# A change to a kernel

A Trainium2 kernel in raw Bass. Each change is traced through the code before it is run; then its result is given, and at the end why.

## The inputs

From the reference program:

~~~python
D_MODEL = 2048
BATCH = 1
SEQ = 256
DEPTH = 2
GRID_W = 64
CTX_LEN = 256
HD = 64
H_A = 8
D_A = H_A * HD
H_B = 12
HKV_B = 4
D_B = H_B * HD
KV_B = HKV_B * HD
H_C = 6
NOPE_C = 128
ROPE_DIM = 64
QK_C = NOPE_C + ROPE_DIM
V_C = 128
D_C = H_C * V_C
Q_LORA = 768
KV_LORA = 512
D_MIX = D_A + D_B + D_C
N_IN = 3 * D_A + D_B + 2 * KV_B + Q_LORA + KV_LORA + ROPE_DIM + D_MIX
NA_ROWS = 8
NA_COLS = 16
SW_WINDOW = 128
SW_BLOCK = 128
Q_BLOCK = 128
ROPE_BASE = 10000.0
ADA_SCALE = 0.5
EPS = 1e-6
NEG_INF = -1e30
DEPTH_2 = 1
MEM_LEN = 256
SG_CHUNK = 128
SG_GROUPS = 8
SG_WIDTH = D_MODEL // 2
SG_GROUP_DIM = SG_WIDTH // SG_GROUPS
GLA_HEADS = 4
GLA_DK = D_MODEL // 2
GLA_DV = D_MODEL
GLA_HEAD_K = GLA_DK // GLA_HEADS
GLA_HEAD_V = GLA_DV // GLA_HEADS
GLA_GATE_RANK = 16
GLA_TAU = 16.0
GLA_CHUNK = 64
GLA_LOG_DECAY_MIN = -1.0
XA_HEADS = 4
XA_HEAD_DIM = 128
XA_WIDTH = XA_HEADS * XA_HEAD_DIM
D_FF = 5632
CONV_WIDTH = 3
_drawn_inputs = setup_inputs
def setup_inputs(seed=0):
    out = dict(first_inputs(seed))
    for name, value in second_inputs(seed + 1).items():
        if name != "x":
            out[name + "_2"] = value
    return out
def setup_inputs(seed=0):
    import zlib
    import numpy as np
    out = dict(_drawn_inputs(seed))
    spreads = {}
    factors = {'norm_w': 8.0,
     'b_ada': 8.0,
     'qn_a': 8.0,
     'kn_a': 8.0,
     'rpb_a': 8.0,
     'qn_b': 8.0,
     'kn_b': 8.0,
     'sink_b': 8.0,
     'qa_norm': 8.0,
     'kva_norm': 8.0,
     'w_qb': 2.855,
     'qn_c': 8.0,
     'kn_c': 8.0,
     'sg_ln_b_2': 64.0,
     'ffn_conv_b_2': 31.608,
     'pre_norm_mix_2': 7.51,
     'sg_ln_g_2': 8.0,
     'sg_b_2': 8.0,
     'gla_w_gate2_2': 8.0,
     'gla_b_gate_2': 24.45,
     'gla_norm_g_2': 8.0,
     'post_norm_mix_2': 8.0,
     'pre_norm_xa_2': 8.0,
     'mem_norm_g_2': 8.0,
     'post_norm_xa_2': 8.0,
     'pre_norm_ffn_2': 8.0,
     'post_norm_ffn_2': 8.0}
    for name, (base, spread) in spreads.items():
        noise = np.random.default_rng([zlib.crc32(name.encode()), seed]).standard_normal(out[name].shape)
        drawn = base * np.exp(spread * noise) if base else spread * noise
        out[name] = __import__('jax').numpy.asarray(drawn.astype(out[name].dtype))
    for name, factor in factors.items():
        out[name] = (out[name] * factor).astype(out[name].dtype)
    return out
~~~

## The kernel

This version passes the check below. Parts that the changes do not touch are left out, as marked.

~~~python
from contextlib import ExitStack
import concourse.bass as bass
from concourse import mybir
F32 = mybir.dt.float32
F32R = mybir.dt.float32r
I32 = mybir.dt.int32
ACT = mybir.ActivationFunctionType
ALU = mybir.AluOpType
AX_X = mybir.AxisListType.X
P = 128
D = 2048
KT = D // P
# ... lines 13 to 15 left out
HD = 64
H_A, H_B, HKV_B, H_C = 8, 12, 4, 6
# ... lines 18 to 24 left out
SC64 = HD ** -0.5
# ... lines 26 to 36 left out
C_ID, C_FLIP, C_COS, C_SIN, C_MA, C_MB, C_TRI, C_BLK, C_SGM = (
# ... lines 38 to 56 left out
class Link:
# ... lines 58 to 63 left out
    def flat(self):
        self.n, self.k = self.n + self.k, 0
    def begin(self, i, start, per):
        self.off = i * per - start * per
    def end(self, iters, per):
        assert self.k == per, (self.k, per)
        self.n, self.k, self.off = self.n + iters * per, 0, 0
def run(eng, n, body, peel=0, link=None, per=0):
    def one(i):
        if link:
            link.flat()
        body(i)
        if link:
            link.flat()
    first, peel = (peel, peel) if peel >= 0 else (0, -peel)
    for i in range(min(first, n)):
        one(i)
    left = n - peel
    if left == 1:
        one(peel)
    elif left > 1:
        if link:
            link.flat()
        with eng.Fori(peel, n) as i:
            if link:
                link.begin(i, peel, per)
            body(i)
        if link:
            link.end(left, per)
def build(nc, A, out, xs):
    ds = bass.ds
    ctx = ExitStack()
    with ctx:
# ... lines 97 to 107 left out
        CN = place("consts", C_N)
        VT = place("vec_t", 116)
        BAT = place("b_ada_t", 96)
        HG = place("head_gain", 16)
        SCT = place("silu_c_t", 32).rearrange("p (s k) -> p k s", s=2)
        SC4 = place("silu_c_split", 64, F32R).rearrange("p (k x) -> p k x", k=KT)
        ADA = place("ada_t", LAYERS * 96).rearrange("p (l f s) -> p l f s", l=LAYERS, s=2)
        AMUL = place("norm_mul", 32).rearrange("p (s k) -> p s k", s=2)
# ... lines 116 to 122 left out
        RI = place("head_rinv", 4 * 35).rearrange("p (t n) -> p t n", t=4)
        SQC = place("c_sums", 8).rearrange("p (t n) -> p t n", t=4)
        RC = place("c_rinv", 8).rearrange("p (t n) -> p t n", t=4)
        NM = place("neg_max", 2)
        SUM = place("exp_sum", 2)
# ... lines 128 to 137 left out
        F = place("f_arena", 24832)
# ... lines 139 to 159 left out
        STQ = F[:, E0 + 6144:E0 + 6656].rearrange("p (t n) -> p t n", t=4)
        STK = F[:, E0 + 6656:E0 + 7168].rearrange("p (t n) -> p t n", t=4)
        QTA, KTA = F[:, E0 + 7168:E0 + 7680], F[:, E0 + 7680:E0 + 8192]
        STB = F[:, E0:E0 + 2048].rearrange("p (j t n) -> p j t n", j=4, t=4)
# ... lines 164 to 177 left out
        ident = CN[:, C_ID:C_ID + P]
        ones = F[:, E0 + 1024:E0 + 1024 + P]
        PS = ctx.enter_context(nc.psum_tensor("ps", [P, 8, NB], F32))
# ... lines 181 to 190 left out
        acc_done, acc_free = sem("acc_done"), sem("acc_free")
# ... lines 192 to 212 left out
        for l in range(LAYERS):
# ... lines 214 to 220 left out
            phase(f"c{l}", H_C, blk("P", A["w_qb"][l], 3, 2, 0, QK_C) + blk("P", A["w_kvb"][l], 2, 2, 0, 2 * NOPE))
# ... lines 222 to 259 left out
        SQ1 = [32 + sum(W1T[:b]) for b in range(9)]
        acc("win0", [4] * 8)
        acc("kpe0", [1])
        acc("c0", [4] * H_C)
# ... lines 264 to 267 left out
        acc("c1", [4] * H_C)
# ... lines 269 to 276 left out
        def acc_at(name, b, per=1, sub=0):
            if isinstance(b, int):
                return AC[name][b * per + sub]
            f1, d1, p1 = AC[name][per + sub]
            f2, d2, p2 = AC[name][2 * per + sub] if 2 * per + sub < len(AC[name]) else (None,) * 3
# ... lines 282 to 284 left out
        def need_free(st, ti):
            f, _, (pf, pt) = st
            if isinstance(pf, int) and pf + pt == 0:
# ... lines 288 to 316 left out
        UN, un = {}, [0]
        def units(name, n):
            UN[name] = un[0]
            un[0] += n
        for l in range(LAYERS):
# ... lines 322 to 324 left out
            units(f"c{l}", H_C * T)
# ... lines 326 to 333 left out
        stage_ready, qk_tr, qk_ready = sem("stage_ready"), sem("qk_tr"), sem("qk_ready")
        s_done, max_ready, exp_done = sem("s_done"), sem("max_ready"), sem("exp_done")
        t_done, pt_ready, o_done, o_evac = sem("t_done"), sem("pt_ready"), sem("o_done"), sem("o_evac")
# ... lines 337 to 389 left out
        CVT = F[:, 7168:7520].rearrange("p (w f) -> p w f", w=4)
# ... lines 391 to 395 left out
        def _(sp):
            for name in order:
                ph = PH[name]
                def body(i, ph=ph):
                    for j, (kind, kts, cols, src) in enumerate(ph.src):
# ... lines 401 to 411 left out
                        elif isinstance(i, int) and i == 0:
# ... lines 413 to 424 left out
                run(sp, ph.iters, body, peel=1)
# ... lines 426 to 503 left out
        def act_hi(act, ph, i, j):
# ... lines 505 to 507 left out
            if not (isinstance(s, int) and s < SPLIT_SLOTS):
# ... lines 509 to 550 left out
        def pe_ada(pe, ph, i, j, ci, n):
            pe.wait_ge(lo_ready, ph.s(i, j) + 1)
            if ci == 0 and not (isinstance(n, int) and n == 0):
# ... lines 554 to 569 left out
        def dve_ada_bias(dve, l, b, n):
            dve.wait_ge(ada_tr, n + 1)
            bias = BAT[:, ds(48 * l + 4 * b, 4)].unsqueeze(2).broadcast_to([P, 4, 2])
            nc.vector.tensor_tensor(ADA[:, l, ds(4 * b, 4), :], ADAP, bias, ALU.add).then_inc(ada_free, 1)
# ... lines 574 to 582 left out
        def pe_units(pe, nb, US, S, V, vdim, PB, PT):
            n = len(US)
            for k in range(n + 2):
# ... lines 586 to 589 left out
                if 1 <= k <= n:
                    u = k - 1
                    pe.wait_ge(exp_done, nb + u + 1)
                    if u:
                        pe.wait_ge(pt_ready, nb + u)
                    for q in range(len(US[u][1])):
                        tr = nc.tensor.transpose(PS[:, 6, q * P:q * P + P], PB[:, u % 2, q * P:q * P + P], ident)
                    tr.then_inc(t_done, 1)
                if k >= 2:
                    u = k - 2
                    pe.wait_ge(pt_ready, nb + u + 1)
                    if u:
                        pe.wait_ge(o_evac, nb + u)
                    kts = US[u][1]
                    for q, kt in enumerate(kts):
                        mm = nc.tensor.matmul(PS[:, 7, 0:vdim], PT[:, u % 2, q * P:q * P + P], V(u, kt),
                                              start=(q == 0), stop=(q == len(kts) - 1))
                    mm.then_inc(o_done, 1)
        def act_units(act, nb, US, PB, PT, sink=None):
            n = len(US)
            for k in range(n + 1):
                if k < n:
                    w = len(US[k][1]) * P
                    act.wait_ge(max_ready, nb + k + 1)
                    ins = nc.scalar.activation(PB[:, k % 2, 0:w], PS[:, 4 + k % 2, 0:w], ACT.Exp,
                                               bias=NM[:, k % 2:k % 2 + 1], accum_out=SUM[:, k % 2:k % 2 + 1])
                    if sink is not None:
                        ins = nc.scalar.activation(ES[:, k % 2:k % 2 + 1], sink(k), ACT.Exp, bias=NM[:, k % 2:k % 2 + 1])
                    ins.then_inc(exp_done, 1)
                if k >= 1:
                    u = k - 1
# ... lines 621 to 629 stand in the diff
                    b = bias(k) if bias else None
                    if b is not None:
                        sl, ap = b
                        L(nc.vector.tensor_tensor(PS[:, 4 + k % 2, sl], PS[:, 4 + k % 2, sl], ap, ALU.add))
                    mx = nc.vector.tensor_reduce(NM[:, k % 2:k % 2 + 1], PS[:, 4 + k % 2, 0:w], AX_X, ALU.max, negate=True)
                    if nsink is not None:
                        L(mx)
                        mx = nc.vector.tensor_tensor(NM[:, k % 2:k % 2 + 1], NM[:, k % 2:k % 2 + 1], nsink(k), ALU.min)
                    mx.then_inc(max_ready, 1)
                if 1 <= k <= n:
                    u = k - 1
                    q = u % 2
                    dve.wait_ge(exp_done, nb + u + 1)
                    if nsink is not None:
                        L(nc.vector.tensor_tensor(SUM[:, q:q + 1], SUM[:, q:q + 1], ES[:, q:q + 1], ALU.add))
                    L(nc.vector.reciprocal(RS[:, u % 4:u % 4 + 1], SUM[:, q:q + 1]))
                if k >= 2:
                    u = k - 2
                    dve.wait_ge(o_done, nb + u + 1)
                    nc.vector.tensor_scalar(dest(u), PS[:, 7, 0:vdim], RS[:, u % 4:u % 4 + 1], None,
                                            ALU.mult).then_inc(o_evac, 1)
        def attn_links(US, bias, sink):
            return sum((2 if sink else 0) + 1 + (1 if bias and bias(k) is not None else 0) for k in range(len(US)))
# ... lines 653 to 665 left out
        def _(pe):
# ... lines 667 to 672 left out
            def tr_tiles(src, T):
                return [lambda b, t=t: nc.tensor.transpose(PS[:, b, t * P:t * P + P], src(t), ident) for t in range(T)]
# ... lines 675 to 677 left out
            def vrow(v, k, o):
                return lambda b: nc.tensor.transpose(PS[:, b, o:o + k], VR[0:k, v, :], ident[0:k, 0:k])
# ... lines 680 to 682 left out
            for name, n, before in (("ada0", 2, 0), ("ada0b", 6, 2)):
                def ada_body(i):
                    for j in range(8):
                        pe_ada(pe, PH[name], i, j, j, before + i)
                        if j == 1 and not (isinstance(i, int) and i == 0):
                            pe_ada_turn(pe, before + i - 1)
                run(pe, n, ada_body, peel=1)
                pe_ada_turn(pe, before + n - 1)
            ada_n = [8]
            for l in range(LAYERS):
# ... lines 693 to 706 left out
                if l == 0:
                    def win_body(i):
                        st = acc_at("win0", i)
                        for c in range(8):
                            pe_block_part(pe, ph, i, S8, c, 2, NB, x1, range(4), st)
                            if c == 1 and not (isinstance(i, int) and i == 0):
                                pe_ada_turn(pe, ada_n[0] + i - 1)
                        for c in range(8):
                            pe_ada(pe, ph, i, 8 + c, c, ada_n[0] + i)
                    run(pe, 8, win_body, peel=1)
                    ada_n[0] += 8
                    pe_ada_turn(pe, ada_n[0] - 1)
                else:
                    for b in range(8):
                        pe_block(pe, ph, b, S8, 2, NB, x1, range(W1T[b]), AC["win1"][b])
                pe_narrow(pe, PH[f"kpe{l}"], ROPE, XT1, AC[f"kpe{l}"][0])
                if l == 0:
                    pe.wait_ge(ada_free, ada_n[0])
                f, _, _ = AC[f"kpe{l}"][0]
                pe.wait_ge(acc_free, f + 1)
                group(TRN[f"kpe{l}"][0], [lambda b, t=t: nc.tensor.transpose(
                    PS[:, b, t * ROPE:t * ROPE + ROPE], KPT[:, t * P:t * P + P], ident[0:ROPE, 0:ROPE]) for t in range(4)])
                pe.wait_ge(tr_free, TRN[f"kpe{l}"][0] + 1)
                US = a_units(T)
# ... lines 731 to 740 stand in the diff
                        hh, t = US[k][0]
                        r = slice(64 * hh, 64 * hh + 64)
                        kr = krange(t)
                        yield nc.tensor.matmul(PS[:, 4 + k % 2, 0:kr.stop - kr.start], QTA[r, t * P:t * P + P],
                                               KTA[r, kr], start=True, stop=True)
                    pe_units(pe, UN[f"a{l}"] + i * len(US), US, S,
                             lambda u, kt: U[:, kt, ds(VA + i * 128 + 64 * US[u][0][0], 64)], HD, PBUF, PTB)
                run(pe, 4, a_body)
                UB = b_units(T)
                def b_body(i):
                    pe.wait_ge(stage_ready, 6 * l + 4 + i + 1)
                    for j in range(4):
                        for t in range(T if j < 3 else 4):
                            tr = nc.tensor.transpose(PS[:, 4 + j, t * P:t * P + P], STB[:, j, t, :], ident)
                        tr.then_inc(qk_tr, 1)
                    pe.wait_ge(qk_ready, 40 * l + 8 + 4 * i + 4)
                    def S(k):
                        j, hh, t = UB[k][0]
                        r = slice(64 * hh, 64 * hh + 64)
                        kr = krange(t)
                        yield nc.tensor.matmul(PS[:, 4 + k % 2, 0:kr.stop - kr.start], QKB[r, j, t * P:t * P + P],
                                               QKB[r, 3, kr], start=True, stop=True)
                    pe_units(pe, UN[f"b{l}"] + i * len(UB), UB, S,
                             lambda u, kt: U[:, kt, ds(VB + i * 128 + 64 * UB[u][0][1], 64)], HD, PBUF, PTB)
                run(pe, 2, b_body)
                pe.wait_ge(o_evac, UN[f"b{l}"] + 2 * len(UB))
                pe.wait_ge(lat_ready, l + 1)
                for k in range(10):
                    col = CQ + k * P
                    group(TRN[f"cq{l}"][0] + k, tr_tiles(lambda t: U[:, t, col:col + P], T if k < 6 else 4))
# ... lines 771 to 777 stand in the diff
                        kts, cols = ph.src[j][1], ph.src[j][2]
                        X, o, kn = (CQT, 0, 6) if j < 2 else (CKVT, QK_C, 4)
                        mm = None
                        for t in range(4):
                            if j == 0:
                                pe.wait_ge(acc_free, need_free(st, t))
                            if j < 2 and t >= T:
                                continue
                            for kk in range(kts):
                                k = (j % 2) * kts + kk
                                mm = nc.tensor.matmul(PS[:, t, o:o + cols], X[:, k, t * P:t * P + P],
                                                      RAW[:, ph.raw_slot(j), kk * cols:(kk + 1) * cols],
                                                      start=(k == 0), stop=(k == kn - 1))
# ... lines 791 to 796 stand in the diff
                        for t in range(T if j < 2 else 4):
                            src = (CS[:, t, lo:lo + n] if j < 2 else CS[:, t, QK_C:QK_C + NOPE] if j == 2
                                   else KRC[:, t, :])
                            tr = nc.tensor.transpose(PS[0:n, 4 + j, t * P:t * P + P], src, ident)
                        tr.then_inc(qk_tr, 1)
                    pe.wait_ge(qk_ready, 40 * l + 16 + 4 * i + 4)
                    def S(k):
                        t = UC[k][0][0]
                        kr = krange(t)
                        o = PS[:, 4 + k % 2, 0:kr.stop - kr.start]
                        yield nc.tensor.matmul(o, QKC[:, 0, t * P:t * P + P], QKC[:, 2, kr], start=True, stop=False)
                        yield nc.tensor.matmul(o, QKC[0:ROPE, 1, t * P:t * P + P], QKC[0:ROPE, 3, kr],
# ... lines 809 to 815 stand in the diff
                    if l == 0:
                        for c in range(8):
                            pe_block_part(pe, ph, b, S8, c, 2, NB, x1, range(T), AC["z0"][b])
                            if c == 1 and b:
                                pe_ada_turn(pe, ada_n[0] + b - 1)
                        for c in range(8):
                            pe_ada(pe, ph, b, 8 + c, c, ada_n[0] + b)
                    else:
                        pe_block(pe, ph, b, S8, 2, NB, x1, range(T), AC["z1"][b])
                if l == 0:
                    ada_n[0] += 4
                    pe_ada_turn(pe, ada_n[0] - 1)
                    pe.wait_ge(ada_free, ada_n[0])
                pe.wait_ge(z_used, 16 * l + 4 * T)
                for k in range(KT):
                    group(TRN[f"y{l}"][0] + k, tr_tiles(lambda t: U[:, t, ocol(k):ocol(k) + P], T))
                ng = 8 if l == 0 else 4
                for k in range(ng):
                    pe.wait_ge(diag_ready, 8 * l + k + 1)
                    group(TRN[f"gate{l}"][0] + k, [lambda b, k=k: nc.tensor.matmul(
                        PS[:, b, :], ones, DIAG[:, k % 2, :], start=True, stop=True)])
# ... lines 837 to 839 left out
                if l == 0:
                    def wout_body(i):
                        st = acc_at("wout0", i)
                        for c in range(8):
                            pe_block_part(pe, ph, i, S8, c, 2, NB, x1, range(4), st)
                            if c == 1 and not (isinstance(i, int) and i == 0):
# ... lines 846 to 848 left out
                    run(pe, 4, wout_body, peel=1)
                    ada_n[0] += 4
                    pe_ada_turn(pe, ada_n[0] - 1)
                else:
                    run(pe, 4, lambda i: pe_block(pe, PH["wout1"], i, S8, 2, NB, x1, range(2), acc_at("wout1", i)))
# ... lines 854 to 857 left out
            run(pe, 4, lambda i: pe_block(pe, PH["uv"], i, S8, 2, NB, hT, range(2), acc_at("uv", i)))
            pe.wait_ge(sg_in, 64)
            pe.wait_ge(tr_free, TRN["sgw"][0])
            for k in range(2):
                group(TRN["sgw"][0] + k, [lambda b, g=g: nc.tensor.transpose(
                    PS[:, b, (g % 4) * P:(g % 4) * P + P], SGWR[:, g, :], ident) for g in range(4 * k, 4 * k + 4)])
# ... lines 864 to 876 left out
            run(pe, 4, ma_body)
            pe_narrow(pe, PH["glr"], GR, [HT[:, 0], HT[:, 1]], AC["glr"][0])
            def qkvo_body(i):
                pe_block(pe, PH["qkvo"], i, S8, 2, NB, hT, range(2), acc_at("qkvo", i))
                if isinstance(i, int) and i == 0:
# ... lines 882 to 887 left out
            run(pe, 12, qkvo_body, peel=1)
            pe.wait_ge(tr_free, TRN["gl"][0] + 4)
            pe.wait_ge(gl_a, 1)
            def gla_body(i):
# ... lines 892 to 898 left out
                for t in range(2):
                    for d in range(2):
                        tr = nc.tensor.transpose(PS[:, 6, (2 * t + d) * P:(2 * t + d + 1) * P],
                                                 BCS[:, t, GK + d * P:GK + d * P + P], ident)
                tr.then_inc(gl_dec, 1)
                pe.wait_ge(gl_qk, 3 * i + 2)
                for X, b in ((QIN, 7), (KIN, 0)):
                    for d in range(2):
                        for t in range(2):
                            tr = nc.tensor.transpose(PS[:, b, (2 * d + t) * P:(2 * d + t + 1) * P],
                                                     X[:, t, d * P:d * P + P], ident)
                    tr.then_inc(gl_tr, 1)
# ... lines 911 to 940 left out
            run(pe, GH, gla_body)
# ... lines 942 to 948 left out
            run(pe, 4, mb_body)
# ... lines 950 to 956 left out
            run(pe, 4, lambda i: pe_block(pe, PH["wo2"], i, S8, 2, NB, hT, range(2), acc_at("wo2", i)))
# ... lines 958 to 966 left out
            for h in range(XH):
                group(TRN["qkx"][0] + h, [lambda b, q=q, h=h: nc.tensor.transpose(
                    PS[:, b, q * P:q * P + P], (QX if q < 2 else KX)[:, q % 2, h * XD:h * XD + XD], ident)
# ... lines 970 to 975 left out
            pe_units(pe, UN["x"], XU, SX, lambda u, kt: VX[:, kt, XU[u][0][0] * XD:XU[u][0][0] * XD + XD], XD, PBX, PTX)
            pe.wait_ge(o_evac, UN["x"] + len(XU))
# ... lines 978 to 983 left out
            run(pe, 2, xo_body)
# ... lines 985 to 989 left out
            group(TRN["conv"][0], [lambda b, w=w: nc.tensor.transpose(
                PS[:, b, 2 * FT * w:2 * FT * w + 2 * FT], VRC[0:2 * FT, w, :], ident[0:2 * FT, 0:2 * FT])
# ... lines 992 to 995 left out
            def up_body(i):
                for b in range(2):
                    for c in range(8):
                        j = 8 * b + c
                        pe.wait_ge(lo_ready, ph.s(i, j) + 1)
                        for f in (2 * (c // 4), 2 * (c // 4) + 1):
                            if c % 4 == 0 and not (isinstance(i, int) and i == 0):
# ... lines 1003 to 1013 left out
            run(pe, 11, up_body, peel=1)
# ... lines 1015 to 1020 left out
            run(pe, 2, dn_body)
        @block.scalar
        def _(act):
# ... lines 1024 to 1027 left out
            def to_split(name, n, tmp, w, scale=None, bias=None):
                n0, s0 = TRN[name]
                for k in range(n):
# ... lines 1031 to 1035 left out
                    if scale is None:
                        nc.scalar.copy(dst, src).then_inc(tr_free, 1)
                    else:
                        nc.scalar.activation(dst, src, ACT.Copy, scale=scale(k)).then_inc(tr_free, 1)
# ... lines 1040 to 1045 left out
            def sums(name, src, T, junk, scale_dst=None):
# ... lines 1047 to 1050 left out
                if scale_dst is not None:
                    act.wait_ge(rinv_ready, m + 1)
                    for t in range(T):
                        ins = nc.scalar.activation(scale_dst[:, t], src[:, t], ACT.Copy, scale=RINV[:, t:t + 1])
# ... lines 1055 to 1058 left out
            def hi_loop(ph, js, evac, peel=1, last=True):
                def body(i):
                    for q, j in enumerate(js):
# ... lines 1062 to 1065 left out
                        elif q == 0 and evac and not (isinstance(i, int) and i == 0):
                            evac(i - 1)
                run(act, ph.iters, body, peel=peel)
                if evac and last and len(js) <= 8:
                    evac(ph.iters - 1)
            def evac_to(name, ph, j, T, dst, fn=ACT.Copy):
# ... lines 1072 to 1081 left out
            nc.scalar.mul(HG[:, 0:2], PS[:, 4, 384:386], SC64)
            nc.scalar.copy(HG[:, 2:4], PS[:, 4, 386:388])
            nc.scalar.mul(HG[:, 4:6], PS[:, 4, 388:390], SC192)
            nc.scalar.copy(HG[:, 6:16], PS[:, 4, 390:400])
# ... lines 1086 to 1088 left out
            for l in range(LAYERS):
# ... lines 1090 to 1100 left out
                for t in range(2):
                    ins = nc.scalar.activation(X4[:, t], X4[:, t], ACT.Copy, scale=RINV[:, t:t + 1])
# ... lines 1103 to 1107 left out
                for k in range(KT):
# ... lines 1109 to 1112 left out
                    for st in range(2):
                        ins = nc.scalar.activation(TMP[:, s % 2, 256 * st:256 * st + 256],
                                                   PS[:, 4 + (n0 + k) % 4, 256 * st:256 * st + 256], ACT.Identity,
                                                   scale=AMUL[:, st, k:k + 1], bias=ADA[:, l, k, st:st + 1])
# ... lines 1117 to 1125 left out
                if l == 0:
                    def win_body(i):
                        for q in S16:
                            act_hi(act, ph, i, q)
                            if q > 8 and q % 2:
                                t = (q - 9) // 2
                                u_evac(i, t, 4, None if isinstance(i, int) and i == 0 else 4 * i + t - 3)
                    run(act, 8, win_body, peel=1)
# ... lines 1134 to 1140 left out
                                    u_evac(b - 1, t, W1T[b - 1], SQ1[b - 1])
                ph = PH[f"kpe{l}"]
                act_hi(act, ph, 0, 0)
                act.wait_ge(ada_free, 16)
                gemm_wait(act, AC[f"kpe{l}"][0], 0, 1, ph, 0, 0)
                nc.scalar.copy(KPT, PS[0:ROPE, 0, :]).then_inc(acc_free, 1)
                def kpe(b):
                    v = b[:, 0:4 * ROPE].rearrange("p (t n) -> p t n", t=4)
                    nc.scalar.activation(SQK, v, ACT.Square).then_inc(ss_ready, 1)
                    return nc.scalar.copy(U[:, :, KPE:KPE + ROPE], v)
                copies(TRN[f"kpe{l}"][0], kpe)
                root(f"u{l}", RI[:, :, 0:34], RI[:, :, 0:34])
                act.wait_ge(rinv_ready, NI[f"u{l}"] + 1)
                for t in range(4):
                    if t < T:
                        nc.scalar.activation(U[:, t, CQ:CQ + Q_LORA], U[:, t, CQ:CQ + Q_LORA], ACT.Copy,
                                             scale=RI[:, t, 32:33])
                    ins = nc.scalar.activation(U[:, t, CKV:CKV + KV_LORA], U[:, t, CKV:CKV + KV_LORA], ACT.Copy,
                                               scale=RI[:, t, 33:34])
                ins.then_inc(lat_ready, 1)
                US = a_units(T)
# ... lines 1162 to 1170 stand in the diff
                def b_body(i):
                    for j in range(4):
                        act.wait_ge(qk_tr, 40 * l + 8 + 4 * i + j + 1)
                        w = P * (T if j < 3 else 4)
                        nc.scalar.copy(QKB[:, j, 0:w], PS[:, 4 + j, 0:w]).then_inc(qk_ready, 1)
                    def sink(k):
                        j, hh, _ = UB[k][0]
                        return GB[:, l, ds(256 + 6 * i + 3 * hh + j, 1)]
                    act_units(act, UN[f"b{l}"] + i * len(UB), UB, PBUF, PTB, sink)
                run(act, 2, b_body)
                for k in range(10):
                    w = P * (T if k < 6 else 4)
                    dst = CQT[:, k, 0:w] if k < 6 else CKVT[:, k - 6, 0:w]
                    v = 96 + 6 * l + k if k < 6 else 108 + 4 * l + k - 6
                    copies(TRN[f"cq{l}"][0] + k, lambda b: nc.scalar.activation(
                        dst, b[:, 0:w], ACT.Copy, scale=VT[:, v:v + 1]))
                ph = PH[f"c{l}"]
                UC = c_units(T)
                def c_body(i):
                    st = acc_at(f"c{l}", i)
                    for t in range(4):
                        if t < 3:
                            act.wait_ge(acc_done, st[1] + t + 1)
                        else:
                            act.wait_ge(plain_used, ph.p(i, 3) + 1)
                        o = 0 if t < T else QK_C
                        nc.scalar.copy(CS[:, t, o:448], PS[:, t, o:448]).then_inc(acc_free, 1)
                    act.wait_ge(acc_free, st[0] + 4)
                    squares([(JUNKC, CS[:, t, 0:QK_C], SQC[:, t, 0:1]) for t in range(T)]
                            + [(JUNKC[:, 0:NOPE], CS[:, t, QK_C:QK_C + NOPE], SQC[:, t, 1:2]) for t in range(4)], c_raw)
                    act.wait_ge(c_ms, 6 * l + i + 1)
                    nc.scalar.activation(RC, SQC, ACT.Sqrt).then_inc(c_rt, 1)
                    for j in range(4):
                        act.wait_ge(qk_tr, 40 * l + 16 + 4 * i + j + 1)
                        w, n = P * (T if j < 2 else 4), (NOPE if j % 2 == 0 else ROPE)
                        if j % 2 == 0:
                            ins = nc.scalar.activation(QKC[:, j, 0:w], PS[:, 4 + j, 0:w], ACT.Copy,
                                                       scale=HG[:, 4 + j + l:5 + j + l])
                        else:
                            ins = nc.scalar.copy(QKC[0:n, j, 0:w], PS[0:n, 4 + j, 0:w])
                        ins.then_inc(qk_ready, 1)
                    act_units(act, UN[f"c{l}"] + i * len(UC), UC, PBC, PTC)
                run(act, H_C, c_body, link=L, per=T + 3)
# ... lines 1214 to 1243 left out
            def sig_loop(name, js):
# ... lines 1245 to 1254 left out
                run(act, 4, body, peel=0)
# ... lines 1256 to 1269 left out
            def log_exp():
                L(nc.scalar.activation(LA, LA, ACT.Exp, scale=-1.0))
            def log_ln():
                nc.scalar.activation(LA, LA, ACT.Ln, bias=1.0).then_inc(gl_l, 1)
# ... lines 1274 to 1290 left out
            def gla_body(i):
# ... lines 1292 to 1298 left out
                nc.scalar.activation(E2, BCS[:, :, 0:GK], ACT.Exp, scale=-1.0).then_inc(gl_exp, 1)
# ... lines 1300 to 1313 left out
            run(act, GH, gla_body)
# ... lines 1315 to 1336 left out
            for j in range(8):
# ... lines 1338 to 1345 left out
                if j == 6:
                    act.wait_ge(rinv_ready, NI["hx"] + 1)
                    for t in range(2):
                        ins = nc.scalar.activation(MRG[:, t], X2[:, t], ACT.Copy, scale=RINV[:, t:t + 1])
# ... lines 1350 to 1360 left out
            act_units(act, UN["x"], XU, PBX, PTX)
# ... lines 1362 to 1383 left out
            def aff(i, b, f):
# ... lines 1385 to 1390 left out
                nc.scalar.activation(CV[:, b, f, :], PS[:, 4 * b + f, 0:256], ACT.Identity, scale=CVT[:, 2, ds(c, 1)],
                                     bias=CVT[:, 3, ds(c, 1)]).then_inc(up_aff, 1)
# ... lines 1393 to 1401 left out
            def up_body(i):
                for b in range(2):
                    for c in range(8):
                        act_hi(act, ph, i, 8 * b + c)
                        pi, pb = (i, 0) if b else (i - 1, 1)
                        if isinstance(pi, int) and pi < 0:
# ... lines 1408 to 1410 left out
            run(act, 11, up_body, peel=1)
# ... lines 1412 to 1430 left out
        def _(dve):
# ... lines 1432 to 1454 left out
            def lo_loop(ph, js, evac=None, links=0, later=None, own=None):
                def body(i):
                    for q, j in enumerate(js):
# ... lines 1458 to 1460 left out
                        for fn, at in ((evac, 0), (later, 3)):
                            if fn and q == at and not (isinstance(i, int) and i == 0):
                                fn(i - 1)
                run(dve, ph.iters, body, peel=1, link=L, per=links)
# ... lines 1465 to 1495 left out
            for l in range(LAYERS):
# ... lines 1497 to 1533 left out
                def u_sums(i, t, n):
                    dve.wait_ge(sq_ready, n + 1)
                    V.tensor_reduce(SSA[:, t, ds(8 * i, 8)], SQ4[:, t, :].rearrange("p (h n) -> p h n", n=HD),
                                    AX_X, ALU.add).then_inc(sq_used, 1)
                if l == 0:
                    ph = PH["win0"]
                    def win_body(i):
                        for q in S16:
                            dve_lo(dve, ph, i, q)
                            if not (isinstance(i, int) and i == 0):
# ... lines 1544 to 1550 left out
                    run(dve, 8, win_body, peel=1)
# ... lines 1552 to 1565 left out
                V.tensor_reduce(SSL[:, :, 0:1], SSA[:, :, CQ // HD:CKV // HD], AX_X, ALU.add)
                L(V.tensor_reduce(SSL[:, :, 1:2], SSA[:, :, CKV // HD:KPE // HD], AX_X, ALU.add))
                V.tensor_scalar(RI[:, :, 0:16], SSA[:, :, 0:16], 1.0 / HD, EPS, ALU.mult, ALU.add)
                V.tensor_scalar(RI[:, :, 16:32], SSA[:, :, QB // HD:VB // HD], 1.0 / HD, EPS, ALU.mult, ALU.add)
                V.tensor_scalar(RI[:, :, 32:33], SSL[:, :, 0:1], 1.0 / Q_LORA, EPS, ALU.mult, ALU.add)
                V.tensor_scalar(RI[:, :, 33:34], SSL[:, :, 1:2], 1.0 / KV_LORA, EPS, ALU.mult, ALU.add)
                dve.wait_ge(ss_ready, m + 1)
                V.tensor_reduce(SSL[:, :, 2:3], SQK, AX_X, ALU.add).then_inc(ms_ready, 1)
                dve.wait_ge(rt_ready, m + 1)
                V.reciprocal(RI[:, :, 0:34], RI[:, :, 0:34]).then_inc(rinv_ready, 1)
                dve.wait_ge(rinv_ready, m + 1)
                for t in range(4):
                    q = U[:, t, QB:QB + 12 * HD].rearrange("p (h n) -> p h n", n=HD)
                    k = U[:, t, KB:KB + 4 * HD].rearrange("p (h n) -> p h n", n=HD)
                    for x, n, tab in ((q, 12, 0), (k, 4, 1)):
                        if t < 2:
                            L(rope(x, RT[:, tab, 0, t], RT[:, tab, 1, t],
                                   SQT[:, 0, 0:n * HD].rearrange("p (h n) -> p h n", n=HD),
                                   SQT[:, 1, 0:n * HD].rearrange("p (h n) -> p h n", n=HD), n))
                        elif t < T or tab == 1:
                            L(TT(x, x, bc(g[tab], n), ALU.mult))
                kl = U[:, 0:2, KPE:KPE + ROPE]
                L(rope2(kl, RT[:, 3], SQT[:, 0, 0:128].rearrange("p (t n) -> p t n", t=2),
                        SQT[:, 0, 128:256].rearrange("p (t n) -> p t n", t=2)))
                kc = U[:, 2:4, KPE:KPE + ROPE]
# ... lines 1591 to 1603 stand in the diff
                            "p h k -> p (h k)"))
# ... lines 1605 to 1612 stand in the diff
                        for hh in range(2):
                            h = 6 * i + 3 * hh + j
                            TT(STB[:, j, 0:T, hh * HD:hh * HD + HD], U[:, 0:T, ds(QB + h * HD, HD)],
                               RI[:, 0:T, ds(16 + h, 1)].broadcast_to([P, T, HD]), ALU.mult)
                    TT(STB[:, 3, :, :].rearrange("p t (h n) -> p t h n", n=HD),
                       U[:, :, ds(KB + i * 128, 128)].rearrange("p t (h n) -> p t h n", n=HD),
                       RI[:, :, ds(28 + 2 * i, 2)].unsqueeze(3).broadcast_to([P, 4, 2, HD]),
                       ALU.mult).then_inc(stage_ready, 1)
                    def bias(k):
                        j, hh, t = UB[k][0]
                        return None if t >= 2 else (slice(128, 256) if t == 0 else slice(0, 128),
                                                    CN[:, C_MB + t * P:C_MB + t * P + P])
                    def dest(u):
                        j, hh, t = UB[u][0]
                        return U[:, t, ds(QB + (6 * i + 3 * hh + j) * HD, HD)]
                    def nsink(k):
                        j, hh, t = UB[k][0]
                        return NSINK[:, ds(6 * i + 3 * hh + j, 1)]
                    dve_units(dve, L, UN[f"b{l}"] + i * len(UB), UB, bias, dest, HD, nsink)
                run(dve, 2, b_body, link=L, per=3 * len(UB) + sum(1 for u in UB if u[0][2] < 2))
                UC = c_units(T)
                def c_body(i):
                    b = 6 * l + i
                    dve.wait_ge(c_raw, b + 1)
                    L(TT(SQC[:, :, 1:2], SQC[:, :, 1:2], SSL[:, :, 2:3], ALU.add))
                    V.tensor_scalar(SQC, SQC, 1.0 / QK_C, EPS, ALU.mult, ALU.add).then_inc(c_ms, 1)
                    dve.wait_ge(c_rt, b + 1)
                    L(V.reciprocal(RC, RC))
                    q = CS[:, 0:T, 0:QK_C]
                    TT(q, q, RC[:, 0:T, 0:1].broadcast_to([P, T, QK_C]), ALU.mult)
                    k = CS[:, :, QK_C:QK_C + NOPE]
                    TT(k, k, RC[:, :, 1:2].broadcast_to([P, 4, NOPE]), ALU.mult)
                    L(TT(KRC, U[:, :, KPE:KPE + ROPE], RC[:, :, 1:2].broadcast_to([P, 4, ROPE]), ALU.mult))
                    if T > 2:
                        qc = CS[:, 2:4, NOPE:QK_C]
                        TT(qc, qc, bc(g[2], 2), ALU.mult)
                    rope2(CS[:, 0:2, NOPE:QK_C], RT[:, 2], RTC[:, 0], RTC[:, 1]).then_inc(c_stage, 1)
                    dve_units(dve, L, UN[f"c{l}"] + i * len(UC), UC, None,
                              lambda u: U[:, UC[u][0][0], ds(CQ + i * NOPE, NOPE)], NOPE)
                run(dve, H_C, c_body, link=L, per=4 + len(UC))
                dve.wait_ge(o_evac, UN[f"c{l}"] + H_C * len(UC))
# ... lines 1654 to 1691 left out
                for k in range(8 if l == 0 else 4):
# ... lines 1693 to 1696 left out
                    TT(DIAG[:, k % 2, :].rearrange("p (f n) -> p f n", f=4), bc(ident, 4), gate,
# ... lines 1698 to 1743 left out
            for k in range(4):
                n, t, gh = TRN["sg"][0] + k, k // 2, k % 2
                dve.wait_ge(tr_done, n + 1)
                for gq in range(4):
                    gg = 4 * gh + gq
                    u = ZU[:, t, gg * P:gg * P + P]
                    ins = V.scalar_tensor_tensor(u, PS[:, 4 + n % 4, gq * P:gq * P + P], HG[:, 8 + gg:9 + gg], u,
# ... lines 1751 to 1781 left out
            run(dve, 12, lambda i: [dve_lo(dve, PH["qkvo"], i, j) for j in range(8)], peel=-3)
# ... lines 1783 to 1808 left out
            run(dve, GH, gla_body)
# ... lines 1810 to 1863 left out
            dve_units(dve, L, UN["x"], XU, None, lambda u: OX[:, XU[u][0][1], XU[u][0][0] * XD:XU[u][0][0] * XD + XD], XD)
            split("ox", 4, TMP2, 256, lambda x, k: YT[:, x, k, :])
            run(dve, 2, lambda i: [dve_lo(dve, PH["xo"], i, j) for j in range(4)])
# ... lines 1867 to 1890 left out
            def up_body(i):
                for b in range(2):
                    for c in range(8):
                        dve_lo(dve, ph, i, 8 * b + c)
                        pi, pb = (i, 0) if b else (i - 1, 1)
                        if isinstance(pi, int) and pi < 0:
# ... lines 1897 to 1899 left out
            run(dve, 11, up_body, peel=1, link=L, per=8)
# ... lines 1901 to 1903 left out
            run(dve, 2, lambda i: [dve_lo(dve, PH["down"], i, j) for j in range(44)])
# ... lines 1905 to 1954 left out
~~~

## The check

Each version is built for the chip and then run in the instruction-level simulator with its race detector on. The run must end, and the outputs must be finite and agree with the reference within bounds. A version can fail by a data race, a semaphore race, a deadlock, NaN or inf, wrong values, a read of memory that it has not written, or a refusal by the build. The simulator fills memory that was never written with NaN and refuses most reads of bytes that still belong to an earlier tile.

## Change 1, to the kernel above

~~~diff
--- before.py
+++ after.py
@@ -621,9 +621,11 @@
                     w = len(US[u][1]) * P
                     act.wait_ge(t_done, nb + u + 1)
                     nc.scalar.copy(PT[:, u % 2, 0:w], PS[:, 6, 0:w]).then_inc(pt_ready, 1)
-        def dve_units(dve, L, nb, US, bias, dest, vdim, nsink=None):
+        def dve_units(dve, L, nb, US, bias, dest, vdim, nsink=None, ahead=None):
             n = len(US)
             for k in range(n + 2):
+                if k == 3 and ahead:
+                    ahead()
                 if k < n:
                     w = len(US[k][1]) * P
                     dve.wait_ge(s_done, nb + k + 1)
@@ -731,10 +733,10 @@
                 def a_body(i):
                     pe.wait_ge(stage_ready, 6 * l + i + 1)
                     for t in range(T):
-                        tr = nc.tensor.transpose(PS[:, 6, t * P:t * P + P], STQ[:, t, :], ident)
+                        tr = nc.tensor.transpose(PS[:, 2, t * P:t * P + P], STQ[:, t, :], ident)
                     tr.then_inc(qk_tr, 1)
                     for t in range(4):
-                        tr = nc.tensor.transpose(PS[:, 7, t * P:t * P + P], STK[:, t, :], ident)
+                        tr = nc.tensor.transpose(PS[:, 3, t * P:t * P + P], STK[:, t, :], ident)
                     tr.then_inc(qk_tr, 1)
                     pe.wait_ge(qk_ready, 40 * l + 2 * i + 2)
                     def S(k):
@@ -771,7 +773,7 @@
                 pe.wait_ge(tr_free, TRN[f"cq{l}"][0] + 10)
                 ph = PH[f"c{l}"]
                 UC = c_units(T)
-                def c_body(i):
+                def c_gemm(i):
                     st = acc_at(f"c{l}", i)
                     for j in range(4):
                         pe.wait_ge(raw_full[ph.raw_slot(j)], ph.raw_full(i, j))
@@ -791,6 +793,9 @@
                             if j == 3 and t < 3:
                                 mm.then_inc(acc_done, 1)
                         mm.then_inc(plain_used, 1)
+                def c_body(i):
+                    if not (isinstance(i, int) and i == H_C - 1):
+                        c_gemm(i + 1)
                     pe.wait_ge(c_stage, 6 * l + i + 1)
                     for j in range(4):
                         n, lo = (NOPE, 0) if j % 2 == 0 else (ROPE, NOPE)
@@ -809,7 +814,9 @@
                                                start=False, stop=True)
                     pe_units(pe, UN[f"c{l}"] + i * len(UC), UC, S,
                              lambda u, kt: CS[:, kt, QK_C + NOPE:QK_C + 2 * NOPE], NOPE, PBC, PTC)
-                run(pe, H_C, c_body)
+                c_gemm(0)
+                run(pe, H_C - 1, c_body)
+                c_body(H_C - 1)
                 pe.wait_ge(o_evac, UN[f"c{l}"] + H_C * len(UC))
                 ph = PH[f"z{l}"]
                 for b in range(4):
@@ -1162,9 +1169,9 @@
                 def a_body(i):
                     b = 40 * l + 2 * i
                     act.wait_ge(qk_tr, b + 1)
-                    nc.scalar.activation(QTA[:, 0:T * P], PS[:, 6, 0:T * P], ACT.Copy, scale=HG[:, l:l + 1]).then_inc(qk_ready, 1)
+                    nc.scalar.activation(QTA[:, 0:T * P], PS[:, 2, 0:T * P], ACT.Copy, scale=HG[:, l:l + 1]).then_inc(qk_ready, 1)
                     act.wait_ge(qk_tr, b + 2)
-                    nc.scalar.activation(KTA, PS[:, 7, :], ACT.Copy, scale=HG[:, 2 + l:3 + l]).then_inc(qk_ready, 1)
+                    nc.scalar.activation(KTA, PS[:, 3, :], ACT.Copy, scale=HG[:, 2 + l:3 + l]).then_inc(qk_ready, 1)
                     act_units(act, UN[f"a{l}"] + i * len(US), US, PBUF, PTB)
                 run(act, 4, a_body)
                 UB = b_units(T)
@@ -1591,13 +1598,14 @@
                 L(TT(kc, kc, bc(g[3], 2), ALU.mult))
                 US = a_units(T)
                 bias_a = [None]
-                def a_body(i):
+                def a_stage(i):
                     for o, n, dst in ((QA, T, STQ), (KA, 4, STK)):
                         h0 = (o // HD) + 2 * i
                         ins = TT(dst[:, 0:n].rearrange("p t (h n) -> p t h n", n=HD),
                                  U[:, 0:n, ds(o + i * 128, 128)].rearrange("p t (h n) -> p t h n", n=HD),
                                  RI[:, 0:n, ds(h0, 2)].unsqueeze(3).broadcast_to([P, n, 2, HD]), ALU.mult)
                     ins.then_inc(stage_ready, 1)
+                def a_body(i):
                     def bias(k):
                         hh, t = US[k][0]
                         return None if t >= 2 else (slice(0, 256), BIASA[:, t, ds(2 * i + hh, 1), :].rearrange(
@@ -1605,8 +1613,13 @@
                     def dest(u):
                         hh, t = US[u][0]
                         return U[:, t, ds(QA + i * 128 + 64 * hh, HD)]
-                    dve_units(dve, L, UN[f"a{l}"] + i * len(US), US, bias, dest, HD)
-                run(dve, 4, a_body, link=L, per=len(US) + sum(1 for u in US if u[0][1] < 2))
+                    dve_units(dve, L, UN[f"a{l}"] + i * len(US), US, bias, dest, HD, None,
+                              None if isinstance(i, int) and i == 3 else lambda: a_stage(i + 1))
+                a_stage(0)
+                run(dve, 3, a_body, link=L, per=len(US) + sum(1 for u in US if u[0][1] < 2))
+                L.flat()
+                a_body(3)
+                L.flat()
                 UB = b_units(T)
                 def b_body(i):
                     for j in range(3):
~~~

### Trace

1. Hunks, in order.
- `dve_units` gains `ahead`, called at k == 3 before that trip's `s_done` wait.
- PE `a_body`: the STQ/STK transposes move from PSUM banks 6/7 to 2/3.
- PE `c_body`: its projection part becomes `c_gemm(i)` (banks 0 to 3, `acc_done`, `plain_used`).
- PE `c_body` now starts with `c_gemm(i + 1)` unless i is H_C - 1.
- PE driver: `c_gemm(0)`, five looped bodies, then `c_body(5)`.
- ACT `a_body`: reads banks 2/3 into QTA/KTA.
- DVE: `a_stage` is split out. Stage 0 is issued up front, later stages via `ahead`, with three looped bodies and then `a_body(3)` between `L.flat()` calls.

2. Does `ahead` always fire, and exactly once? Taking T = 4 for l = 0 and T = 2 for l = 1, as the `range(2)`/`range(4)` uses suggest, US holds two heads times T units, so n = 8 or 4. The loop over `range(n + 2)` passes k = 3 in both. Stages come from `a_stage(0)` and from bodies 0, 1, 2. Four `stage_ready` increments result, which matches PE's `6 * l + i + 1` for i = 0..3 and the b phase's offset `6 * l + 4`. The counts hold.

3. Can stage i+1 overwrite STQ/STK while PE still transposes stage i? At k == 3 DVE has passed `dve.wait_ge(s_done, nb + k + 1)` for k = 0, 1, 2. The S matmuls follow `pe.wait_ge(qk_ready, 40 * l + 2 * i + 2)`, and ACT raises that only after `qk_tr`. The transposes have therefore finished, and that `qk_ready` wait closes the question. The U columns read are QA/KA + (i+1)*128, while `dest` for body i writes QA + i*128 + 64*hh: disjoint.

4. Are banks 2/3 free for the a transposes? Before the kpe transposes PE executes `pe.wait_ge(acc_free, f + 1)`, which covers earlier evacuations counted by ACT. For i+1, PE has already waited for both `qk_ready` counts of i, raised by the ACT reads of banks 2 and 3. The first c projection comes after the last such wait. No two engines meet there.

5. With `stage_ready` now early, is bank 7 still protected across a bodies? In `pe_units`, u = 0 skips the `o_evac` wait. The first O matmul of body i+1 needs `pt_ready`, hence `t_done`, `exp_done` and `max_ready` of its unit 0. DVE raises that `max_ready` after the last `tensor_scalar(dest(u), PS[:, 7, ...` of body i. The Trainium skill's PSUM page describes the VectorE queue as strict FIFO, so bank 7 has been read by then. Bank 6 is covered by `pe.wait_ge(pt_ready, nb + u + 1)` for the last unit of body i.

6. QTA/KTA, PBUF and PTB across a bodies: ACT waits on `qk_tr` of i+1, raised by PE transposes that follow all matmuls of body i. The skill's TensorE page says matmuls start and complete in program order, so the old readers are done.

7. Link counts: `a_stage` uses no L. The looped body consumes `len(US)` reciprocals plus the bias adds, equal to `per`, so the assertion in `end` is met. The trailing `a_body(3)` sits between two flats exactly as `one(i)` does in `run`.

8. Projection numbering on PE: calls run `c_gemm(0)`, then i+1 = 1..5 from the loop i = 0..4; `c_body(5)` adds none. That is six projections, equal to H_C. `need_free` is partly left out and not guessed at; its wait precedes the j == 0 writes for each t. The RAW reads follow `raw_full`, and the release of the slots comes through `plain_used`, which PE raises earlier than before. No cycle appears in the printed waits.

9. Which orderings did the old position of the projection provide? In the old body, `c_gemm(i+1)` was queued behind `pe_units` of i. `acc_done` for i+1 therefore meant that PE had finished every O matmul of i. Those matmuls read `CS[:, kt, QK_C + NOPE:QK_C + 2 * NOPE]`, which is columns 320..447. Now PE runs `c_gemm(i+1)` before even `pe.wait_ge(c_stage, ...)` of i.

10. Who writes CS next? ACT `c_body(i+1)` does `nc.scalar.copy(CS[:, t, o:448], PS[:, t, o:448])` with o = 0 or 192. Columns 320..447 are included for all four t. CS carries no iteration index, so it is one buffer.

11. What holds that copy back? Trip i = 0, l = 0, T = 4, taking `c_units(T)` as T units (DVE's `per=4 + len(UC)`, ACT's `per=T + 3`):
- ACT copies CS for head 0, raising `acc_free` four times.
- PE then runs `c_gemm(1)` and raises `acc_done` three times and `plain_used` through j = 3, all before any unit of head 0.
- `act_units` for head 0 ends at k = 4 with `act.wait_ge(t_done, nb + 4)`, the PT copy and `pt_ready` nb+4.
- ACT enters `c_body(1)`: its `acc_done` waits for t = 0..2 and its `plain_used` wait for t = 3 are already met, so the CS copies start.

12. PE at that moment: at k = 4 it issues the transposes of u = 3 (`t_done` nb+4), then the O matmul group of u = 2. At k = 5 it waits `pt_ready` nb+4 and `o_evac` nb+3, then runs the O group of u = 3, reading V from CS. ACT's CS copies follow its own `pt_ready` increment directly. Nothing on ACT waits for `o_done`, `o_evac` or a later PE increment. The group of u = 3 thus has no order against the writes to CS columns 320..447; u = 2 may overlap too.

13. Could another wait order them indirectly? Between the end of `act_units` and the first copy, the printed body has only the `acc_done`/`plain_used` waits, and no lines are left out there. The later waits on `c_ms` and `qk_tr` come after the copies. DVE's `o_done` waits for u = 2 and u = 3 do not gate ACT before `c_ms`. The suspicion stands. Middle trips (i = 1..4) behave alike. Head 5 has no successor within its layer.

14. Weighing: the a-phase changes hold. The c-phase move drops the only order between PE's last V reads of head i and ACT's overwrite of CS for head i+1, first between heads 0 and 1 of layer 0. Wrong values could follow, but the unordered read and write come first. The forecast is a data race on CS.

Verdict before the run: it fails with a data race (chance of passing: 4 in 100).

### Result

The version failed with a data race.

~~~text
RaceCondition: Single-core race (core 0)
WRITE(f_arena_79) without proper synchronization with prior op READ(f_arena_79) which is PE instruction #3031, but this WRITE is only synchronized with PE instructions through #3028.
Prior Instruction I-3946 :  PE Matmult wait:S[o_evac]>=R[PE_tmp_3922] out=[dt.float32@ps_set+3584:[[4096, 128], [1, 128]]] in=[dt.float32@f_arena_79_set+9152:[[24832, 128], [1, 128]], dt.float32@f_arena_79_set+13440:[[24832, 128], [1, 128]]] start_tensor_calc=True stop_tensor_calc=False tile_size=(128, 128) tile_position=(0, 0) 
Current Instruction I-12745 : ACT TensorCopy wait:S[acc_done]>=R[Activation_tmp_12742] out=[dt.float32@f_arena_79_set+8832:[[24832, 128], [1, 448]]] in=[dt.float32@ps_set+1024:[[4096, 128], [1, 448]]]  update:S[acc_free]++1
~~~

## Trying a fix

Steps 9 to 13 found this. The READ is PE's O matmul, #3031, into bank 7 with V at 9152; the WRITE is ACT's CS copy of t = 2 from 8832, and 8832 + 320 = 9152. ACT must wait for the previous head's last `o_done` before copying.

~~~diff
--- before.py
+++ after.py
@@ -1196,4 +1196,5 @@
                 def c_body(i):
                     st = acc_at(f"c{l}", i)
+                    act.wait_ge(o_done, UN[f"c{l}"] + i * len(UC))
                     for t in range(4):
                         if t < 3:
~~~

The wait makes all O matmuls of head i finish before any CS copy of head i+1. PE needs only head i's `acc_free` for `c_gemm(i + 1)` and then runs the units of head i, so no cycle forms; at i = 0 the count covers the b phase. The early projection stays. The remaining risk is a hidden fault in left-out lines, such as RAW loads released earlier, or in layer 1, which likely had not run fully. Chance of passing: 87 in 100.

The patched version passed the check.

The passing run confirms that the added `o_done` wait closes the race, and shows no second fault; it was not run on a chip. The patch cures the fault and keeps the early projection. It gives up the overlap of ACT's CS copies with the previous head's last O matmuls. "PE needs only head i's `acc_free`" is false: `c_gemm` also has `pe.wait_ge(raw_full[ph.raw_slot(j)], ph.raw_full(i, j))`.

## Why change 1 failed

The write to CS must be ordered after the V reads; the rule comes from the message. Before the change PE's queue gave that order: `c_gemm(i + 1)`'s work stood behind `pe_units` of head i, so its `acc_done` covered those reads too.

A chip run could be harmed too: the skill's architecture page says unsynchronised engines on the same memory are a real hazard. Not run on a chip.

The trace in hindsight. The forecast was right. Steps 9 to 12 decided it, and they hold: `acc_done` no longer implied finished V reads, and nothing made ACT wait on `o_done`. The result settles CS, read by PE and rewritten by ACT, as the pair. The patched version passed with the a-phase moves in place, so the check found no fault in what steps 3 to 6 accepted. Step 4 leaned partly on left-out lines about earlier PSUM users, step 8 on `need_free`, and steps 2 and 11 on unseen definitions of the unit lists; steps 2, 8 and 11 say so, step 4 does not.

To carry over. When a producer's work for the next trip is hoisted ahead of the current trip's consumers on one engine, check every buffer whose reuse on another engine was ordered only through that producer's semaphore, and look for a wait on the consumers' own completion or on something ordered after it.
